# A change to a kernel

A Trainium2 kernel in raw Bass. Each change is traced through the code before it is run; then its result is given, and at the end why.

## The inputs

From the reference program:

~~~python
D_MODEL = 1024
BATCH = 1
SEQ = 256
DEPTH = 2
EPS = 1e-6
BLOCK_Q = 128
D_FF = 2816
GLA_HEADS = 4
GLA_DK = 64
GLA_DV = 128
GLA_GATE_RANK = 16
GLA_GATE_NORMALIZER = 16.0
GLA_CHUNK = 64
FOX_HEADS = 8
FOX_DH = 64
DSA_HEADS = 16
DSA_DH = 64
DSA_LATENT = 256
IDX_HEADS = 8
IDX_DIM = 64
TOPK_MAX = 256
T5_BUCKETS = 32
T5_MAX_DIST = 128
N_EVEN = (DEPTH + 1) // 2
N_ODD = DEPTH // 2
EVEN_SIZES = (GLA_HEADS * GLA_DK, GLA_HEADS * GLA_DK, GLA_HEADS * GLA_DV, GLA_HEADS * GLA_DV, GLA_GATE_RANK,
              FOX_HEADS * FOX_DH, FOX_HEADS * FOX_DH, FOX_HEADS * FOX_DH, FOX_HEADS)
ODD_SIZES = (DSA_HEADS * DSA_DH, DSA_LATENT, IDX_HEADS * IDX_DIM, IDX_DIM, IDX_HEADS)
D_IN_EVEN = sum(EVEN_SIZES)
D_IN_ODD = sum(ODD_SIZES)
EVEN_SPLITS = tuple(int(v) for v in np.cumsum(EVEN_SIZES)[:-1])
ODD_SPLITS = tuple(int(v) for v in np.cumsum(ODD_SIZES)[:-1])
D_MIX_EVEN = GLA_HEADS * GLA_DV + FOX_HEADS * FOX_DH
D_MIX_ODD = DSA_HEADS * DSA_DH
N_HEADS = 8
def setup_inputs(seed=0):
    out = dict(first_inputs(seed))
    for name, value in second_inputs(seed + 1).items():
        if name != "x":
            out[name + "_2"] = value
    return out
def setup_inputs(seed=0):
    import zlib
    import numpy as np
    out = dict(_drawn_inputs(seed))
    spreads = {}
    factors = {'gla_b_gate': 5.069,
     'gla_norm_g': 3.243,
     'mla_kv_norm_g': 8.0,
     'final_norm_g': 2.691,
     'conv_dw_b_2': 7.91,
     'conv_ln_g_2': 26.032,
     'conv_ln_b_2': 24.769}
    for name, (base, spread) in spreads.items():
        noise = np.random.default_rng([zlib.crc32(name.encode()), seed]).standard_normal(out[name].shape)
        drawn = base * np.exp(spread * noise) if base else spread * noise
        out[name] = __import__('jax').numpy.asarray(drawn.astype(out[name].dtype))
    for name, factor in factors.items():
        out[name] = (out[name] * factor).astype(out[name].dtype)
    return out
~~~

## The kernel

This version passes the check below. Parts that the changes do not touch are left out, as marked.

~~~python
import math
from contextlib import ExitStack
import numpy as np
import concourse.bass as bass
from concourse import mybir
ALU = mybir.AluOpType
ACT = mybir.ActivationFunctionType
F32 = mybir.dt.float32
F32R = mybir.dt.float32r
I32 = mybir.dt.int32
P = 128
T = 256
TB = T // P
D = 1024
KT = D // P
# ... lines 16 to 33 left out
ALPHA = 4 ** 0.25
RING = 4
AHEAD = 3
# ... lines 37 to 42 left out
DOWN = {"ffn": (8, 8, 6), "sq": (8, 8, 8, 8)}
FF_TILES = FF // P
FF2_TILES = FF2 // P
V_NORM, V_FINAL, V_GLA, V_MLA, V_MIXG, V_MIXB, V_FFNG, V_FFNB = 0, 48, 56, 57, 59, 75, 91, 107
V_DWB, V_CLNG, V_CLNB, V_ADA = 0, 8, 16, 24
# ... lines 48 to 78 left out
    for n, row, at in VECTORS:
# ... lines 80 to 98 left out
def weight_chunks(a):
    def columns(w, starts, width=256):
        return [tiles(w)[:, :, at:at + width] for at in starts]
# ... lines 102 to 126 left out
class Signal:
    def __init__(self, sem):
        self.sem, self.first, self.times, self.total = sem, {}, {}, 0
    def plan(self, stage, times):
        self.first[stage], self.times[stage] = self.total, times
        self.total += times
    def at(self, stage, n=None):
        return self.first[stage] + (self.times[stage] if n is None else n)
def build(nc, A, out, upto=None):
    ctx = ExitStack()
    def sb(name, shape, dt=F32):
        return ctx.enter_context(nc.sbuf_tensor(name, shape, dt))
    def signal(name):
        return Signal(ctx.enter_context(nc.semaphore(name)))
    STAGES = [("rms", "rms0"), ("ffn", "ffn0"), ("rms", "rms1"), ("even", "even"), ("rms", "rms2"), ("ffn", "ffn1"),
# ... lines 142 to 146 left out
    if upto is not None:
        STAGES = STAGES[:[s for _, s in STAGES].index(upto) + 1]
    KIND = {s: k for k, s in STAGES}
    CHUNKS_OF = {"ffn": 2 * FF_STEPS + 4 * len(DOWN["ffn"]), "sq": FF2_STEPS + 4 * len(DOWN["sq"]), "even": 16, "odd": 11, "mix": 26}
    base, n_chunks = {}, 0
    for kind, s in STAGES:
# ... lines 153 to 159 left out
    xn = sb("xn", [P, KT, T])
# ... lines 161 to 165 left out
    rstd = sb("rstd", [P, T])
    ident = sb("ident", [P, P])
    ones = sb("ones", [P, P])
    vecT = sb("vecT", [P, 4, P])
# ... lines 170 to 172 left out
    early = sb("early", [P, 1])
    nm = sb("nm", [P, 4, 2])
    rs = sb("rs", [P, 4, 2])
    ri = sb("ri", [P, 4, 2])
    cmask = sb("cmask", [P, 384])
    tri = sb("tri", [P, P])
    trib = sb("trib", [P, P], I32)
# ... lines 180 to 185 stand in the diff
    arena = sb("arena", [P, ARENA])
    hx = nc.alloc_sbuf_tensor_at("hx", [P, FF2_TILES, 2, T], F32R, offset=arena_at)
    class Carver:
        def __init__(self, at=0):
# ... lines 190 to 195 left out
    TWO = ("p (f t) -> p f t", {"f": 2})
# ... lines 197 to 204 left out
    qy = c.take(4 * T, "p (b t) -> p b t", b=4)
# ... lines 206 to 254 left out
    six, sixq = c.take(512, TWO[0], f=2), c.take(512, TWO[0], f=2)
# ... lines 256 to 270 left out
    yt = c.take(2 * 512, "p (b t) -> p b t", b=2)
    ptmp = c.take(2 * 2 * T, "p (b c t) -> p b c t", b=2, c=2)
    assert c.at <= FF2_TILES * 2 * T
    psum = ctx.enter_context(nc.psum_tensor("bank", [P, 8, 512], F32))
# ... lines 275 to 281 stand in the diff
    lo_made = signal("lo_made")
    chunk_used = signal("chunk_used")
    x_loaded = [signal(f"x_loaded{q}") for q in range(4)]
    vec_loaded = signal("vec_loaded")
    const_made = signal("const_made")
    x_ready = signal("x_ready")
    sq_made = signal("sq_made")
    stat_made = signal("stat_made")
    gate_scaled = signal("gate_scaled")
    silu_scaled = signal("silu_scaled")
    root_made = signal("root_made")
    early_sum = signal("early_sum")
    fold_step = signal("fold_step")
    four_folded = signal("four_folded")
# ... lines 296 to 301 stand in the diff
    inv_made = signal("inv_made")
    spread = signal("spread")
    rstd_made = signal("rstd_made")
    xn_made = signal("xn_made")
    xh_made = signal("xh_made")
    xl_made = signal("xl_made")
# ... lines 308 to 310 left out
    left_added = signal("left_added")
    tile_done = signal("tile_done")
# ... lines 313 to 347 left out
    ada_made = signal("ada_made")
# ... lines 349 to 353 left out
    rope_dve = signal("rope_dve")
    ao_made = signal("ao_made")
    cln_pe = signal("cln_pe")
# ... lines 357 to 363 stand in the diff
    x_of, xstage, heads_of = {}, "in", {}
    DEFERRED = [r for (k, r), (n, _) in zip(STAGES, STAGES[1:]) if k == "rms" and n in ("ffn", "odd")]
    for kind, s in STAGES:
        x_of[s] = xstage
        if kind == "rms":
            for g, n in ((sq_made, KT), (stat_made, 1), (root_made, 1), (rstd_made, 1)):
                g.plan(s, n)
# ... lines 371 to 395 left out
        if kind == "mod":
            for g in (xn_made, xh_made, xl_made):
                g.plan(s, KT)
        if kind == "mix":
            heads_of[s] = 8
            proj_out.plan(s, 18)
# ... lines 402 to 418 stand in the diff
        if kind in ("ffn", "sq"):
            steps = FF_STEPS if kind == "ffn" else FF2_STEPS
            right_out.plan(s, steps * (2 if kind == "ffn" else 1))
            if kind == "ffn":
                for g in (b_made, act_made, gate_scaled, silu_scaled):
                    g.plan(s, steps)
# ... lines 425 to 430 left out
    def xr(stage, k):
        src = x_of[stage]
        return x_ready.at(src, k + 1 if x_ready.times[src] == KT else k // 2 + 1)
    XL_FIRST = {"even": 1, "odd": 0}
    X_TILE = {"even": 4, "odd": 0, "mix0": 0, "mix1": 0}
    def gain(s, k):
        return vec(0, V_NORM + int(s[3:]) * KT + k)
    def flat(v):
# ... lines 439 to 444 stand in the diff
    EVEN = ["small", 0, "z", 1, "gk", 2, "G", 3, "decay", 4, 5, "kt", 6, "A", 7, "kv", 8, "o", 9, "norm", 10, "spread"]
    E_K, E_Q, E_V, E_G, F_Q, F_K, F_V = 0, 1, 2, 4, 6, 8, 10
    def heads(name, first=0, last=8):
# ... lines 448 to 460 left out
    def ada(l, part, k, plus_one=0):
        return adaT[:, l, plus_one, part * KT + k:part * KT + k + 1]
# ... lines 463 to 467 left out
    def of_heads(s, k):
        if KIND[s] == "mix":
            return xh[:, k, :], xl[:, k, :]
        first, rest, n = (ox, oy, 4) if s == "odd" else (ex, ey, 6)
        return tuple((first[:, k, i, :] if k < n else rest[:, k - n, i, :]) for i in range(2))
# ... lines 473 to 485 left out
    NEXT = {s: n for (_, s), (_, n) in zip(STAGES, STAGES[1:])}
# ... lines 487 to 543 left out
                sp.dma_start(ada_raw[:, slot, :], A["ada"][n + (24 * l + first), :, :]).then_inc(ada_loaded[slot].sem, 16)
# ... lines 545 to 593 left out
        for kind, s in STAGES:
# ... lines 595 to 629 left out
        for at in (0, 256):
# ... lines 631 to 700 left out
        for kind, s in STAGES:
# ... lines 702 to 712 left out
    def _(pe):
        def three(o, wa, wb, ma, mb, start, stop, **kw):
            pe.matmul(o, wa, ma, start=start, stop=False, **kw)
            pe.matmul(o, wa, mb, start=False, stop=False, **kw)
            return pe.matmul(o, wb, ma, start=False, stop=stop, **kw)
        def tile_of(c, k, m, n):
            at = slice(k * n + m * P, k * n + (m + 1) * P)
            return wh[:, c % RING, at], wl[:, c % RING, at]
        def pe_setup():
            pe.wait_ge(const_made.sem, N_CONST)
        def keep_clock(count, b=5):
            for _ in range(count):
                pe.matmul(bank[b][:, 0:P], ident[:, :], ident[:, :], start=True, stop=True)
        def pe_rms(s, at=bank[STAT][:, 0:T]):
# ... lines 727 to 735 left out
        def pe_early(s):
            pe.wait_ge(four_folded.sem, four_folded.at(s))
            pe.matmul(bank[STAT][:, 0:T], ones[:, :], six[:, 0, :], start=True, stop=False)
            for k in (4, 5):
                pe.wait_ge(x_ready.sem, xr(s, k))
                last = pe.matmul(bank[STAT][:, 0:T], ones[:, :], x[:, k, :], start=False, stop=(k == 5))
            last.then_inc(early_sum.sem, 1)
# ... lines 743 to 788 left out
        def pe_first_chunk(s, c, moving):
# ... lines 790 to 795 left out
            last.then_inc(chunk_used.sem, 1)
        def pe_first_two(s, c0, moving):
            for n in range(2):
# ... lines 799 to 801 left out
                for k, m in tiles:
                    if (n, k, m) == (0, 6, 0):
                        pe_rms(moving)
                    if n == 0 and m == 0:
                        pe.wait_ge(xl_made.sem, xl_made.at(moving, k + 1))
                    last = three(bank[4 + n][:, m * T:(m + 1) * T], *tile_of(c, k, m, T), xh[:, k, :], xl[:, k, :],
                                 start=(k == 0 and (m == 0 or n == 1)), stop=(k == KT - 1), skip_group_check=True)
                last.then_inc(chunk_used.sem, 1)
        def pe_chunk(s, n, c, tokens_out):
# ... lines 811 to 823 left out
            last.then_inc(chunk_used.sem, 1)
        def ready(s, k):
            return {"mix": 4 + 1 + k // 2, "even": 1 + max(0, k - 3), "odd": k + 1}[KIND[s]]
        def out_part(s, c0, ks, j):
            pe.wait_ge(lo_made.sem, c0 + j + 1)
            for m in range(2):
                for k in ks:
                    pe.wait_ge(xl_made.sem, xl_made.at(s, ready(s, k)))
                    last = three(bank[2 + j][:, m * T:(m + 1) * T], *tile_of(c0 + j, k, m, T), *of_heads(s, k),
                                 start=(k == 0 and m == 0), stop=(k == KT - 1), skip_group_check=True)
            if ks[0] > 0:
                last.then_inc(chunk_used.sem, 1)
        def pe_out(s, c0):
            if KIND[s] == "mix":
                pe.wait_ge(merged.sem, merged.at(s, 2))
            for ks in (range(0, 4), range(4, KT)):
                for j in range(2):
                    if ks[0] > 0 or KIND[s] == "mix":
                        out_part(s, c0, ks, j)
            for j in range(2, 4):
                c = c0 + j
# ... lines 845 to 859 stand in the diff
            q, k, v, _ = att_of(s)
            c0 = base[s]
            def last_values(m):
# ... lines 863 to 870 left out
                if m == 1:
                    last.then_inc(chunk_used.sem, 1)
# ... lines 873 to 896 left out
            def output(p):
                pe.wait_ge(proj_out.sem, proj_out.at(s, F_V + 1 + p // 2))
                pe.wait_ge(pt_out.sem, pt_out.at(s, 2 * p + 2))
                if p >= 2:
                    pe.wait_ge(xl_made.sem, xl_made.at(s, XL_FIRST[s] + p - 1))
# ... lines 902 to 1108 left out
        def pe_mix(s, moving):
# ... lines 1110 to 1171 left out
            for n in range(4):
                c, first = c0 + 18 + n, (0, 4, 2, 6)[n]
                pe.wait_ge(lo_made.sem, c + 1)
                pe.wait_ge(xl_made.sem, xl_made.at(s, 1 if n < 2 else 4))
                for m in range(4):
# ... lines 1177 to 1181 left out
                    for k in range(4):
                        if (n, m, k) == (0, 0, 3):
                            pe.wait_ge(xl_made.sem, xl_made.at(s, 2))
# ... lines 1185 to 1188 left out
                last.then_inc(chunk_used.sem, 1)
            pe_out(s, c0 + 22)
        def pe_ln(s):
            def columns(at, src, k, start, stop):
                for b in range(TB):
# ... lines 1194 to 1228 stand in the diff
            if kind == "rms":
                if s not in DEFERRED:
                    pe_rms(s)
                    keep_clock(15 if s == "final" else 13)
                moving = s
            if kind in ("ffn", "sq"):
# ... lines 1235 to 1246 left out
    def _(act):
        def hi(c):
            if c >= n_chunks:
                return
            act.wait_ge(loaded[c % RING].sem, 16 * (c // RING + 1))
            at = wide(c)
            act.activation(wh[:, c % RING, at], raw[:, c % RING, at], ACT.Copy).then_inc(hi_made.sem, 1)
        def act_squares(s, tiles):
            for k in tiles:
                if s == "rms0":
                    act.wait_ge(x_loaded[k // 2].sem, 16)
                else:
                    act.wait_ge(x_ready.sem, xr(s, k))
                act.activation(xn[:, k, :], x[:, k, :], ACT.Square).then_inc(sq_made.sem, 1)
        def fetch(func):
            act.activation(early[:, :], epsc[:, 0:1], func)
        def act_split(s, k):
            if s == "rms0":
                act.wait_ge(x_loaded[k // 2].sem, 16)
            else:
                act.wait_ge(x_ready.sem, xr(s, k))
            act.activation(xh[:, k, :], x[:, k, :], ACT.Identity, scale=gain(s, k)).then_inc(xh_made.sem, 1)
# ... lines 1269 to 1274 left out
        def act_root(s, at):
            act.wait_ge(stat_made.sem, stat_made.at(s))
            act.activation(root[:, :], at, ACT.Sqrt, scale=1.0 / D, bias=epsc[:, 0:1]).then_inc(root_made.sem, 1)
        def act_rms(s):
            if s in DEFERRED:
# ... lines 1280 to 1283 left out
                late = range(0 if s == "rms0" else 6, KT)
# ... lines 1285 to 1299 left out
            for k in range(KT):
                act.wait_ge(xn_made.sem, xn_made.at(s, k + 1))
                act.activation(xh[:, k, :], xn[:, k, :], ACT.Copy).then_inc(xh_made.sem, 1)
            hi(base[s] + 2)
        def act_ffn(s):
            n_in, steps = ffn_chunks(s)
            c0 = base[s]
            def step(st):
                c = c0 + n_in * st
                mine = slice(2 * st, 2 * st + 2)
                if n_in == 1:
                    act.wait_ge(chunk_used.sem, c + 1)
# ... lines 1312 to 1321 left out
                act.wait_ge(chunk_used.sem, c + 1)
# ... lines 1323 to 1328 left out
                act.wait_ge(chunk_used.sem, c + 2)
# ... lines 1330 to 1334 left out
                    act.wait_ge(c_loaded.sem, 16)
                    act.activation(csil[:, :], csil[:, :], ACT.Silu).then_inc(ada_summed.sem, 1)
            for st in range(steps):
# ... lines 1338 to 1351 stand in the diff
                    hi(c + AHEAD)
                if g >= 1 and j == 1:
                    act_split_early(NEXT[s], range(2 * g - 2, 2 * g))
                if KIND[s] == "sq" and (g, j) == (3, 0):
                    act_early_mean(NEXT[s])
                if KIND[s] == "sq" and (g, j) == (3, 1):
# ... lines 1358 to 1366 left out
        def act_out_of(s, n, c, func=ACT.Copy, pj=pj):
            act.wait_ge(chunk_used.sem, c + 1)
# ... lines 1369 to 1372 left out
        def act_pairs(s):
# ... lines 1374 to 1385 left out
            def upper(p):
                act.wait_ge(pv_made.sem, pv_made.at(s, 2 * p + 2))
                act.activation(of_heads(s, X_TILE[s] + p)[0], bank[p % 2][:, 0:T], ACT.Copy).then_inc(xh_made.sem, 1)
# ... lines 1389 to 1409 left out
        def act_even(s):
# ... lines 1411 to 1427 left out
            def decays():
# ... lines 1429 to 1435 left out
                for m in range(2):
                    for ch in range(4):
                        end = (ch + 1) * CH
                        act.activation(eke[:, m, end - CH:end], gs[:, m, end - CH:end], ACT.Exp, scale=-1.0,
                                       bias=gs[:, m, end - 1:end])
# ... lines 1441 to 1468 left out
        def act_odd(s):
# ... lines 1470 to 1480 left out
            def head_weights():
                act.wait_ge(mla_pe.sem, M_PE["widx"])
                act.activation(wixT.rearrange("p b h -> p (b h)"), bank[6][:, 0:16], ACT.Copy, scale=8 ** -0.5).then_inc(mla_act.sem, 1)
            def index(first):
                for h in range(first, first + 4):
# ... lines 1486 to 1488 left out
                    act.activation(rl[:, h % 2, :], bank[QUAD[h % 4]][:, 0:384], ACT.Relu, scale=SCALE).then_inc(mla_act.sem, 1)
# ... lines 1490 to 1493 left out
            def values():
                act.wait_ge(bias_loaded.sem, 16)
                act.activation(bias8, bias8, ACT.Copy, scale=8.0).then_inc(bias_scaled.sem, 1)
# ... lines 1497 to 1514 left out
        def act_rope():
            for dst, at in ((sinT, 1), (cosT, 3)):
                act.wait_ge(rope_made.sem, at)
                act.activation(dst, red, ACT.Sin).then_inc(rope_made.sem, 1)
        def act_mod(s, before):
            i = MODS.index(s)
            act.wait_ge(fold_made.sem, i // 2 + 1)
            for k in range(KT):
                act.wait_ge(xn_made.sem, xn_made.at(s, k + 1))
                act.activation(xh[:, k, :], xn[:, k, :], ACT.Identity, bias=fold[:, i, 1, k:k + 1]).then_inc(xh_made.sem, 1)
            if KIND[before] == "ln":
                act.activation(rstd[:, :], RSTD, ACT.Copy).then_inc(rstd_made.sem, 1)
            hi(base[s] + 2)
        def act_ln_bias(s):
# ... lines 1529 to 1537 stand in the diff
                act.wait_ge(ada_summed.sem, ada_summed.at("ffn3"))
            for step in MIX:
                if isinstance(step, int):
                    act_chunk(s, step, c0 + step, ACT.Sigmoid if step in (2, 3) else ACT.Copy, pm)
# ... lines 1542 to 1567 left out
            act.wait_ge(chunk_used.sem, c0 + 18)
            act.wait_ge(ao_made.sem, ao_made.at(s, 3))
            act.activation(xh[:, 0:3, :], ao[:, 0:3, :], ACT.Copy).then_inc(xh_made.sem, 1)
# ... lines 1571 to 1573 left out
            act.activation(xh[:, 3, :], ao[:, 3, :], ACT.Copy).then_inc(xh_made.sem, 1)
# ... lines 1575 to 1577 left out
            act.activation(flat(ctmp), flat(cacc), ACT.Square).then_inc(cln_act.sem, 1)
            act.wait_ge(cln_pe.sem, cln_pe.at(s, 2))
            act.activation(root[:, :], bank[7][:, 0:T], ACT.Sqrt, scale=1.0 / CW, bias=epsc[:, 1:2]).then_inc(cln_act.sem, 1)
            fetch(ACT.Silu)
            hi(c0 + 18 + AHEAD)
            for ct in range(CT):
                act.wait_ge(cln_dve.sem, cln_dve.at(s, 2 + ct))
                act.activation(ctmp[:, ct, :], cacc[:, ct, :], ACT.Silu, bias=vec(1, V_CLNB + 4 * l + ct)).then_inc(cln_act.sem, 1)
            for q in range(2):
                act.wait_ge(cln_act.sem, cln_act.at(s, 4 + 2 * q))
                act.activation(xh[:, 4 + 2 * q:6 + 2 * q, :], ctmp[:, 2 * q:2 * q + 2, :], ACT.Copy).then_inc(xh_made.sem, 1)
            hi(c0 + 19 + AHEAD)
            for i in range(4):
                if i == 2:
                    hi(c0 + 20 + AHEAD)
# ... lines 1593 to 1626 stand in the diff
            if s == STAGES[-1][1]:
                act_ln_bias(s)
        for kind, s in STAGES:
            if kind == "rms":
                act_rms(s)
            if kind in ("ffn", "sq"):
# ... lines 1633 to 1644 left out
    def _(dve):
        def lo(c):
            if c >= n_chunks:
                return
            dve.wait_ge(hi_made.sem, c + 1)
            at = wide(c)
# ... lines 1651 to 1656 stand in the diff
        both = rstd[:, :].unsqueeze(1).broadcast_to((P, 2, T))
        def out_of(s, n, b):
            dve.wait_ge(chunk_used.sem, base[s] + n + 1)
            dve.tensor_tensor(pj[:, n, :].rearrange("p (m t) -> p m t", m=2), bank[b].rearrange("p (m t) -> p m t", m=2), both,
                              ALU.mult).then_inc(proj_out.sem, 1)
        def dve_split(s, tiles):
            if s in DEFERRED:
                for k in tiles:
                    dve.wait_ge(xh_made.sem, xh_made.at(s, k + 1))
                    dve.scalar_tensor_tensor(out=xl[:, k, :], in0=x[:, k, :], scalar=gain(s, k), in1=xh[:, k, :].bitcast(F32),
                                             op0=ALU.mult, op1=ALU.subtract).then_inc(xl_made.sem, 1)
        def dve_root(s):
            dve.wait_ge(root_made.sem, root_made.at(s))
            dve.reciprocal(rstd[:, :], root[:, :]).then_inc(rstd_made.sem, 1)
        def dve_rms(s):
# ... lines 1672 to 1680 left out
            if s in DEFERRED:
                lo(base[s] + 2)
                if NEXT[s] == "odd":
                    dve_root(s)
                return
            dve_root(s)
            if s == "final":
# ... lines 1688 to 1694 stand in the diff
            lo(base[s] + 2)
        def dve_early(s):
# ... lines 1697 to 1708 stand in the diff
            dve.wait_ge(ada_loaded[n % 2].sem, ada_landed(s, n))
            for j in range(2):
                w = ada_raw[:, n % 2, j * D:(j + 1) * D]
# ... lines 1712 to 1714 left out
            col, bias = 2 * (first + n), V_ADA + 48 * l + 2 * (first + n)
            dve.tensor_tensor(adaT[:, l, 0, col:col + 2], dots[:, n % 2, :], vecT[:, 1, bias:bias + 2], ALU.add).then_inc(ada_biased.sem, 1)
        def dve_ffn(s):
            n_in, steps = ffn_chunks(s)
            c0 = base[s]
            def step(st):
# ... lines 1721 to 1735 left out
                if st == 0:
                    dve_root(NORM_OF[s])
                    dve.wait_ge(rstd_made.sem, rstd_made.at(NORM_OF[s]))
# ... lines 1739 to 1741 left out
                dve.tensor_tensor(ra, ra, both, ALU.mult).then_inc(gate_scaled.sem, 1)
                lo(c + AHEAD)
                dve.wait_ge(act_made.sem, act_made.at(s, st + 1))
                dve.tensor_tensor(fs, fs, both, ALU.mult).then_inc(silu_scaled.sem, 1)
# ... lines 1746 to 1760 left out
            if KIND[s] == "sq":
                dve.wait_ge(x_ready.sem, x_ready.at(x_of[s]))
            for g, j, c, _, _ in down_chunks(s):
                if j == len(DOWN[KIND[s]]) - 1:
                    for m in range(2):
                        dve.wait_ge(*((tile_done.sem, tile_done.at(s, g + 1)) if m == 0 else (chunk_used.sem, c + 1)))
                        k = 2 * g + m
                        if KIND[s] == "ffn":
# ... lines 1769 to 1778 stand in the diff
                        dve.scalar_tensor_tensor(out=x[:, k, :], in0=bank[2 * (g % 2) + m][:, T:2 * T], scalar=scale, in1=x[:, k, :],
                                                 op0=ALU.mult, op1=ALU.add).then_inc(x_ready.sem, 1)
                if c < last:
                    lo(c + AHEAD)
                if g >= 1 and j == 1:
                    dve_split(NEXT[s], range(2 * g - 2, 2 * g))
# ... lines 1785 to 1794 left out
        def dve_pairs(s, halves=None):
# ... lines 1796 to 1814 left out
            def rest(p):
                i = XL_FIRST[s] + p
                dve.wait_ge(xh_made.sem, xh_made.at(s, i + 1))
                high, low = of_heads(s, X_TILE[s] + p)
                dve.tensor_tensor(low, bank[p % 2][:, 0:T], high.bitcast(F32), ALU.subtract).then_inc(xl_made.sem, 1)
# ... lines 1820 to 1836 left out
        def dve_out(s, c0):
            for j in range(4):
                dve.wait_ge(chunk_used.sem, c0 + j + 1)
                xs = x[:, 2 * j:2 * j + 2, :].rearrange("p k t -> p (k t)")
# ... lines 1841 to 1845 left out
        def dve_even(s):
# ... lines 1847 to 1863 left out
            def decayed():
                dve.wait_ge(gla_act.sem, G_ACT["decays"])
                dve.wait_ge(proj_out.sem, proj_out.at(s, 2))
                flat = lambda v: v.rearrange("p m t -> p (m t)")
# ... lines 1868 to 1920 left out
        def dve_odd(s):
# ... lines 1922 to 1963 left out
            dve.wait_ge(rstd_made.sem, rstd_made.at("rms4"))
# ... lines 1965 to 1981 left out
        def dve_ada(s):
# ... lines 1983 to 1985 left out
            dve.tensor_scalar(adaT[:, l, 1, at], adaT[:, l, 0, at], 1.0, None, ALU.add).then_inc(ada_made.sem, 1)
        def dve_fold(l):
            norms = [((V_FINAL, None) if l == 0 else (V_FFNG, V_FFNB)), (V_MIXG + l * KT, V_MIXB + l * KT)]
            part = lambda n, plus_one: adaT[:, l, plus_one, n * KT:(n + 1) * KT]
            dve.wait_ge(ada_made.sem, 2 * l + 2)
            for n, (g, b) in enumerate(norms):
# ... lines 1992 to 1995 left out
                else:
                    link(dve.tensor_tensor(fold[:, i, 1, :], vecT[:, 0, b:b + KT], part(3 * n + 1, 1), ALU.mult))
                    last = dve.tensor_tensor(fold[:, i, 1, :], fold[:, i, 1, :], part(3 * n, 0), ALU.add)
            last.then_inc(fold_made.sem, 1)
        def dve_mod(s, before):
            i = MODS.index(s)
            dve.wait_ge(fold_made.sem, i // 2 + 1)
# ... lines 2003 to 2009 stand in the diff
                dve.wait_ge(xh_made.sem, xh_made.at(s, k + 1))
# ... lines 2011 to 2026 stand in the diff
            if last:
                dve.wait_ge(spread.sem, spread.at(s))
                dve.wait_ge(cen_made.sem, cen_made.at(s))
# ... lines 2030 to 2036 stand in the diff
                dve.wait_ge(ada_summed.sem, ada_summed.at("ffn3"))
            taps = [(j, ct) for j in range(CONV_K) for ct in range(2)] + [(j, ct) for j in range(POOL_TAPS, CONV_K) for ct in (2, 3)]
            def convolve(count):
                for j, ct in taps[:count]:
                    w, src = vec(2 + l, j * CT + ct), hpad[:, ct, j:j + T]
# ... lines 2042 to 2052 left out
                    if j == 0:
                        dve.wait_ge(glu_made.sem, glu_made.at(s))
                        dve.tensor_scalar(acc, src, w, vec(1, V_DWB + 4 * l + ct), ALU.mult, ALU.add).then_inc(conv_made.sem, 1)
# ... lines 2056 to 2116 left out
            for i, at in enumerate((slice(0, 3), slice(3, 4))):
                dve.wait_ge(xh_made.sem, xh_made.at(s, i + 1))
                dve.tensor_tensor(xl[:, at, :], ao[:, at, :], xh[:, at, :].bitcast(F32), ALU.subtract).then_inc(xl_made.sem, 1)
# ... lines 2120 to 2124 left out
            def gate_attention(n):
                dve.wait_ge(chunk_used.sem, c0 + 18 + n + 1)
# ... lines 2127 to 2130 left out
            def merge(n):
                dve.wait_ge(chunk_used.sem, c0 + 20 + n + 1)
                for q in range(2):
# ... lines 2134 to 2136 left out
                    dve.tensor_tensor(m, m, t, ALU.add).then_inc(merged.sem, 1)
                for i in (2 * n, 2 * n + 1):
                    dve.wait_ge(xh_made.sem, xh_made.at(s, 4 + i + 1))
                    at = slice(2 * i, 2 * i + 2)
                    dve.tensor_tensor(xl[:, at, :], xn[:, at, :], xh[:, at, :].bitcast(F32), ALU.subtract).then_inc(xl_made.sem, 1)
# ... lines 2142 to 2147 left out
            for q in range(2):
                dve.wait_ge(xh_made.sem, xh_made.at(s, 3 + q))
                dve.tensor_tensor(xl[:, 4 + 2 * q:6 + 2 * q, :], ctmp[:, 2 * q:2 * q + 2, :],
                                  xh[:, 4 + 2 * q:6 + 2 * q, :].bitcast(F32), ALU.subtract).then_inc(xl_made.sem, 1)
            lo(c0 + 18 + AHEAD)
            link(gate_attention(1))
            lo(c0 + 19 + AHEAD)
            merge(0)
            lo(c0 + 20 + AHEAD)
# ... lines 2157 to 2188 stand in the diff
            if kind == "rms":
                dve_rms(s)
            if kind in ("ffn", "sq"):
# ... lines 2192 to 2219 left out
~~~

## The check

Each version is built for the chip and then run in the instruction-level simulator with its race detector on. The run must end, and the outputs must be finite and agree with the reference within bounds. A version can fail by a data race, a semaphore race, a deadlock, NaN or inf, wrong values, a read of memory that it has not written, or a refusal by the build. The simulator fills memory that was never written with NaN and refuses most reads of bytes that still belong to an earlier tile.

## Change 1, to the kernel above

~~~diff
--- before.py
+++ after.py
@@ -180,6 +180,7 @@
     wsm = sb("wsm", [P, KT, 136])
     bfox = sb("bfox", [P, 1])
     csil = sb("csil", [P, D])
+    vecA = sb("vecA", [P, V_FFNB + 2 * KT - V_FINAL])
     dots = sb("dots", [P, 2, 2])
     even_const = sb("even_const", [P, 8 * P + 3 * T])
     arena_at = -(-nc.sbuf_base // 32) * 32
@@ -275,7 +276,7 @@
     bank = [psum[:, i, :] for i in range(8)]
     STAT = 6
     RSTD, LATE = bank[STAT][:, T:2 * T], bank[7][:, 0:T]
-    LATE_COLS, SQUARE_COLS = bank[STAT][:, 0:TB], bank[STAT][:, TB:2 * TB]
+    LATE_COLS, SQUARE_COLS = bank[5][:, 0:TB], bank[STAT][:, TB:2 * TB]
     QUAD = (0, 1, 4, 5)
     loaded = [signal(f"loaded{i}") for i in range(RING)]
     hi_made = signal("hi_made")
@@ -296,6 +297,8 @@
     six_folded = signal("six_folded")
     early_mean = signal("early_mean")
     late_sum = signal("late_sum")
+    late_cols = signal("late_cols")
+    vec_scaled = signal("vec_scaled")
     late_moved = signal("late_moved")
     dsq_made = signal("dsq_made")
     var_made = signal("var_made")
@@ -357,7 +360,6 @@
     cln_act = signal("cln_act")
     cln_dve = signal("cln_dve")
     merged = signal("merged")
-    y_out = signal("y_out")
     cen_made = signal("cen_made")
     ln_made = signal("ln_made")
     stored = signal("stored")
@@ -402,17 +404,15 @@
             glu_made.plan(s, 1)
             conv_made.plan(s, CONV_K * 2 + (CONV_K - POOL_TAPS) * 2)
             for g, n in ((rope_pe, 4), (rope_dve, 4), (ao_made, 4), (cln_pe, 2), (cln_act, 2 + CT), (cln_dve, 1 + CT),
-                         (xh_made, 2 + 2 + 4), (xl_made, 2 + 2 + 4), (merged, 4), (y_out, 4), (x_ready, 4)):
+                         (xh_made, 2 + 2 + 4), (xl_made, 2 + 2 + 4), (merged, 4), (tile_done, 1), (x_ready, KT)):
                 g.plan(s, n)
             xstage = s
         if kind == "ln":
-            for g, n in ((four_folded, 1), (six_folded, 1), (early_sum, 1), (early_mean, 1), (late_sum, 1), (late_moved, 1), (stat_made, 1), (dsq_made, 1), (var_made, 1), (root_made, 1),
-                         (inv_made, 1), (spread, 1), (cen_made, 4), (sq_made, 4), (rstd_made, int(s != STAGES[-1][1])), (ln_made, KT),
+            for g, n in ((four_folded, 1), (six_folded, 1), (early_sum, 1), (early_mean, 1), (late_sum, 1), (late_cols, 1), (late_moved, 1), (stat_made, 1), (dsq_made, 1), (var_made, 1), (root_made, 1),
+                         (inv_made, 1), (spread, 1), (cen_made, 3 + 4), (sq_made, 5), (rstd_made, int(s != STAGES[-1][1])), (ln_made, KT),
                          (x_ready, KT)):
                 g.plan(s, n)
             xstage = s
-        if kind == "sq":
-            y_out.plan(s, KT)
         if s in heads_of:
             for g in (score_made, ns_made, p_made, pn_made, pt_made, pt_out, pv_made):
                 g.plan(s, heads_of[s])
@@ -439,6 +439,10 @@
         return v.rearrange("p k t -> p (k t)")
     def vec(tile, row):
         return vecT[:, tile, row:row + 1]
+    def out_bank(s, j, m):
+        return bank[0 if KIND[s] == "mix" and (j, m) == (3, 0) else 2 + j % 2][:, m * T:(m + 1) * T]
+    def residual(s, row):
+        return vec(0, row) if s == STAGES[-1][1] else vecA[:, row - V_FINAL:row - V_FINAL + 1]
     G_PE = {n: i + 1 for i, n in enumerate(["z", "G", "kt", "A", "kv", "o", "ostat", "ospread"])}
     G_ACT = {n: i + 1 for i, n in enumerate(["glow", "z", "lnz", "lnf", "gs", "decays", "keT", "osq", "oroot", "orstd"])}
     G_DVE = {n: i + 1 for i, n in enumerate(["fz", "zabs", "fabs", "gk", "fsum", "decayed", "A", "state", "oinv", "o"])}
@@ -845,15 +849,17 @@
                 pe.wait_ge(lo_made.sem, c + 1)
                 if j >= 2:
                     if KIND[s] == "mix":
-                        pe.wait_ge(y_out.sem, y_out.at(s, j - 1))
+                        pe.wait_ge(x_ready.sem, x_ready.at(s, 2 * (j - 1)))
                     else:
                         pe.wait_ge(x_ready.sem, x_ready.at(s, j - 1))
                 for m in range(2):
-                    if KIND[s] == "mix" and j == 3 and m == 1:
-                        pe_early(NEXT[s])
                     for k in range(KT):
-                        last = three(bank[2 + j % 2][:, m * T:(m + 1) * T], *tile_of(c, k, m, T), *of_heads(s, k),
+                        if KIND[s] == "mix" and (j, m, k) == (3, 0, 4):
+                            pe_early(NEXT[s])
+                        last = three(out_bank(s, j, m), *tile_of(c, k, m, T), *of_heads(s, k),
                                      start=(k == 0), stop=(k == KT - 1))
+                    if KIND[s] == "mix" and (j, m) == (3, 0):
+                        last.then_inc(tile_done.sem, 1)
                 last.then_inc(chunk_used.sem, 1)
         def pe_pairs(s):
             pairs = heads_of[s] // 2
@@ -1194,35 +1200,30 @@
                     last = pe.matmul(at[:, b:b + 1], src[:, k, b * P:(b + 1) * P], ones[:, 0:1], start=(start and b == 0), stop=stop,
                                      skip_group_check=True)
                 return last
-            def first_six(start):
-                pe.wait_ge(six_folded.sem, six_folded.at(s))
-                return columns(SQUARE_COLS, sixq, 0, start, False)
-            folded_first = s[3] == "b"
-            if folded_first:
-                first_six(True)
-            keep_clock(6)
-            for k in (6, 7):
-                pe.wait_ge(x_ready.sem, xr(s, k))
-                last = pe.matmul(LATE, ones[:, :], x[:, k, :], start=(k == 6), stop=(k == 7))
-            last.then_inc(late_sum.sem, 1)
-            for k in (6, 7):
-                columns(LATE_COLS, x, k, k == 6 and not folded_first, k == 7)
-            if not folded_first:
+            keep_clock(4)
+            pe.wait_ge(x_ready.sem, xr(s, 6))
+            pe.matmul(LATE, ones[:, :], x[:, 6, :], start=True, stop=False)
+            columns(LATE_COLS, x, 6, True, False)
+            pe.wait_ge(six_folded.sem, six_folded.at(s))
+            columns(SQUARE_COLS, sixq, 0, False, False)
+            if s[3] == "a":
                 pe.wait_ge(sq_made.sem, sq_made.at(s, 3))
                 for k in (4, 5):
                     columns(SQUARE_COLS, xn, k, False, False)
-                first_six(False)
             pe.wait_ge(sq_made.sem, sq_made.at(s, 4))
-            for k in (6, 7):
-                last = columns(SQUARE_COLS, xn, k, False, k == 7)
-            last.then_inc(stat_made.sem, 1)
-            keep_clock(6)
+            columns(SQUARE_COLS, xn, 6, False, False)
+            pe.wait_ge(x_ready.sem, xr(s, 7))
+            pe.matmul(LATE, ones[:, :], x[:, 7, :], start=False, stop=True).then_inc(late_sum.sem, 1)
+            columns(LATE_COLS, x, 7, False, True).then_inc(late_cols.sem, 1)
+            pe.wait_ge(sq_made.sem, sq_made.at(s, 5))
+            columns(SQUARE_COLS, xn, 7, False, True).then_inc(stat_made.sem, 1)
+            keep_clock(4)
             pe.wait_ge(inv_made.sem, inv_made.at(s))
             for b in range(TB):
                 last = pe.matmul(RSTD[:, b * P:(b + 1) * P], col[:, 2, b:b + 1].broadcast_to((P, P)), ident[:, :], start=True, stop=True)
             last.then_inc(spread.sem, 1)
             if s != STAGES[-1][1]:
-                keep_clock(7)
+                keep_clock(6)
         pe_setup()
         moving = None
         for (_, before), (kind, s) in zip([(None, None)] + STAGES, STAGES):
@@ -1338,14 +1339,6 @@
                 step(st)
             last = base[s] + CHUNKS_OF[KIND[s]] - 1
             for g, j, c, _, _ in down_chunks(s):
-                if KIND[s] == "sq" and j == len(DOWN["sq"]) - 1:
-                    for m in range(2):
-                        act.wait_ge(*((tile_done.sem, tile_done.at(s, g + 1)) if m == 0 else (chunk_used.sem, c + 1)))
-                        k = 2 * g + m
-                        if k >= 4:
-                            act.wait_ge(left_added.sem, left_added.at(s, k - 3))
-                        act.activation(qy[:, k % 4, :], bank[2 * (g % 2) + m][:, 0:T], ACT.Identity,
-                                       scale=ada(int(s[2:]), 5, k, 1)).then_inc(y_out.sem, 1)
                 if g >= 1 and j == 0 and KIND[NEXT[s]] == "rms":
                     act_squares(NEXT[s], range(2 * g - 2, 2 * g))
                 if c < last:
@@ -1529,9 +1522,10 @@
             if s == "final":
                 return
             l, b = int(s[2]), V_MIXB if s[3] == "a" else V_FFNB
+            act.wait_ge(vec_scaled.sem, 1)
             for k in range(KT):
                 act.wait_ge(ln_made.sem, ln_made.at(s, k + 1))
-                act.activation(x[:, k, :], x[:, k, :], ACT.Identity, bias=vec(0, b + KT * l + k)).then_inc(x_ready.sem, 1)
+                act.activation(x[:, k, :], x[:, k, :], ACT.Identity, bias=residual(s, b + KT * l + k)).then_inc(x_ready.sem, 1)
         def act_mix(s):
             l, c0 = int(s[3:]), base[s]
             if s == "mix0":
@@ -1593,34 +1587,26 @@
                 act.wait_ge(merged.sem, merged.at(s, i + 1))
                 act.activation(xh[:, 2 * i:2 * i + 2, :], xn[:, 2 * i:2 * i + 2, :], ACT.Copy).then_inc(xh_made.sem, 1)
             hi(c0 + 21 + AHEAD)
-            act.wait_ge(ada_made.sem, 2 * l + 2)
-            act_scaled(s, c0 + 22, l, 2)
-        def act_scaled(s, c0, l, part):
-            for j in range(4):
-                act.wait_ge(chunk_used.sem, c0 + j + 1)
-                if j >= 2:
-                    act.wait_ge(x_ready.sem, x_ready.at(s, j - 1))
-                for m in range(2):
-                    last = act.activation(yt[:, j % 2, m * T:(m + 1) * T], bank[2 + j % 2][:, m * T:(m + 1) * T], ACT.Identity,
-                                          scale=ada(l, part, 2 * j + m, 1))
-                last.then_inc(y_out.sem, 1)
-                if j < 3:
-                    hi(c0 + j + AHEAD)
+            act_mix_out(s, c0 + 22)
+        def act_mix_out(s, c0):
+            for j in range(3):
+                hi(c0 + j + AHEAD)
                 if j == 2:
                     act_early_mean(NEXT[s])
-                    act_square(NEXT[s], 0)
-            for q in (1, 2):
-                act_square(NEXT[s], q)
+                    for q in range(3):
+                        act_square(NEXT[s], q)
         def act_early_mean(s):
             act.wait_ge(early_sum.sem, early_sum.at(s))
             act.activation(rstd[:, :], bank[STAT][:, 0:T], ACT.Copy, scale=1.0 / (6 * P)).then_inc(early_mean.sem, 1)
             fetch(ACT.Sqrt)
         def act_square(s, q):
-            act.wait_ge(cen_made.sem, cen_made.at(s, q + 1)) if q < 3 else act.wait_ge(x_ready.sem, xr(s, 7))
+            act.wait_ge(cen_made.sem, cen_made.at(s, q + 1))
             act.activation(xn[:, 2 * q:2 * q + 2, :], x[:, 2 * q:2 * q + 2, :], ACT.Square).then_inc(sq_made.sem, 1)
         def act_ln(s):
-            act_square(s, 3)
-            act.wait_ge(stat_made.sem, stat_made.at(s))
+            for k in (6, 7):
+                act.wait_ge(x_ready.sem, xr(s, k))
+                act.activation(xn[:, k, :], x[:, k, :], ACT.Square).then_inc(sq_made.sem, 1)
+            act.wait_ge(late_cols.sem, late_cols.at(s))
             act.activation(dsq[:, :], LATE_COLS, ACT.Square, scale=1.0 / D).then_inc(dsq_made.sem, 1)
             act.wait_ge(var_made.sem, var_made.at(s))
             act.activation(col[:, 1, :], col[:, 0, :], ACT.Sqrt, bias=epsc[:, 1:2]).then_inc(root_made.sem, 1)
@@ -1651,6 +1637,7 @@
             dve.tensor_tensor(wl[:, c % RING, at], raw[:, c % RING, at], wh[:, c % RING, at].bitcast(F32), ALU.subtract).then_inc(lo_made.sem, 1)
         def dve_setup():
             dve.wait_ge(vec_loaded.sem, 16)
+            dve.tensor_scalar(vecA[:, :], vecT[:, 0, V_FINAL:V_FFNB + 2 * KT], ALPHA, None, ALU.mult).then_inc(vec_scaled.sem, 1)
         def xrest(s, k):
             dve.wait_ge(xh_made.sem, xh_made.at(s, k + 1))
             dve.tensor_tensor(xl[:, k, :], xn[:, k, :], xh[:, k, :].bitcast(F32), ALU.subtract).then_inc(xl_made.sem, 1)
@@ -1688,7 +1675,7 @@
                 return
             dve.wait_ge(rstd_made.sem, rstd_made.at(s))
             for k in range(KT):
-                scaled(xn, V_NORM + int(s[3:]) * KT, k).then_inc(xn_made.sem, 1)
+                scaled(xn, gain(s, k), k).then_inc(xn_made.sem, 1)
                 if k >= 1:
                     xrest(s, k - 1)
             xrest(s, KT - 1)
@@ -1697,12 +1684,12 @@
             dve.wait_ge(early_mean.sem, early_mean.at(s))
             both = rstd[:, :].unsqueeze(1).broadcast_to((P, 2, T))
             late = x[:, 6:8, :]
-            dve.scalar_tensor_tensor(out=late, in0=both, scalar=-1.0 / ALPHA, in1=late, op0=ALU.mult, op1=ALU.add).then_inc(late_moved.sem, 1)
+            dve.scalar_tensor_tensor(out=late, in0=both, scalar=-1.0, in1=late, op0=ALU.mult, op1=ALU.add).then_inc(late_moved.sem, 1)
             for q in range(3):
                 xs = x[:, 2 * q:2 * q + 2, :]
                 dve.tensor_tensor(xs, xs, both, ALU.subtract).then_inc(cen_made.sem, 1)
         def scaled(dst, gain, k, rstd=rstd[:, :]):
-            return dve.scalar_tensor_tensor(out=dst[:, k, :], in0=x[:, k, :], scalar=vec(0, gain + k), in1=rstd,
+            return dve.scalar_tensor_tensor(out=dst[:, k, :], in0=x[:, k, :], scalar=gain, in1=rstd,
                                             op0=ALU.mult, op1=ALU.mult)
         def ada_dots(s, n):
             l, first = ADA_OF[s]
@@ -1769,10 +1756,9 @@
                             dve.scalar_tensor_tensor(out=x[:, k, :], in0=bank[2 * (g % 2) + m][:, 0:T], scalar=0.5, in1=x[:, k, :],
                                                      op0=ALU.mult, op1=ALU.add).then_inc(left_added.sem, 1)
                         else:
-                            dve.wait_ge(y_out.sem, y_out.at(s, k + 1))
                             if k == 6:
                                 dve.wait_ge(late_moved.sem, late_moved.at(NEXT[s]))
-                            dve.scalar_tensor_tensor(out=x[:, k, :], in0=x[:, k, :], scalar=ALPHA, in1=qy[:, k % 4, :],
+                            dve.scalar_tensor_tensor(out=x[:, k, :], in0=bank[2 * (g % 2) + m][:, 0:T], scalar=ada(int(s[2:]), 5, k, 1), in1=x[:, k, :],
                                                      op0=ALU.mult, op1=ALU.add).then_inc(left_added.sem, 1)
                         scale = 0.5 if KIND[s] == "ffn" else ada(int(s[2:]), 5, k, 1)
                         dve.wait_ge(left_added.sem, left_added.at(s, k + 1))
@@ -2003,7 +1989,6 @@
             src = RSTD if KIND[before] == "ln" else rstd[:, :]
             if KIND[before] == "ln":
                 dve.wait_ge(spread.sem, spread.at(before))
-                dve.wait_ge(cen_made.sem, cen_made.at(before))
             else:
                 dve.wait_ge(rstd_made.sem, rstd_made.at(before))
             def rest(k):
@@ -2011,16 +1996,21 @@
                 dve.scalar_tensor_tensor(out=xl[:, k, :], in0=xn[:, k, :], scalar=fold[:, i, 1, k:k + 1], in1=xh[:, k, :].bitcast(F32),
                                          op0=ALU.add, op1=ALU.subtract).then_inc(xl_made.sem, 1)
             for k in range(KT):
+                if KIND[before] == "ln":
+                    dve.wait_ge(cen_made.sem, cen_made.at(before, 3 + k // 2 + 1))
                 dve.scalar_tensor_tensor(out=xn[:, k, :], in0=x[:, k, :], scalar=fold[:, i, 0, k:k + 1], in1=src,
                                          op0=ALU.mult, op1=ALU.mult).then_inc(xn_made.sem, 1)
                 if k >= 1:
                     rest(k - 1)
+                if KIND[before] == "ln" and k in (0, 1):
+                    dve_centred(before, 2 + k)
             rest(KT - 1)
             lo(base[s] + 2)
         def dve_ln_gain(s):
             if s == "final":
+                dve.wait_ge(vec_scaled.sem, 1)
                 for k in range(KT):
-                    scaled(x, V_FINAL, k).then_inc(x_ready.sem, 1)
+                    scaled(x, residual(s, V_FINAL + k), k).then_inc(x_ready.sem, 1)
                 return
             l, g = int(s[2]), V_MIXG if s[3] == "a" else V_FFNG
             last = s == STAGES[-1][1]
@@ -2030,7 +2020,7 @@
             else:
                 dve.wait_ge(rstd_made.sem, rstd_made.at(s))
             for k in range(KT):
-                scaled(x, g + KT * l, k, RSTD if last else rstd[:, :]).then_inc(ln_made.sem, 1)
+                scaled(x, residual(s, g + KT * l + k), k, RSTD if last else rstd[:, :]).then_inc(ln_made.sem, 1)
         def dve_mix(s):
             l, c0 = int(s[3:]), base[s]
             if s == "mix0":
@@ -2157,32 +2147,40 @@
             merge(1)
             lo(c0 + 21 + AHEAD)
             dve.wait_ge(x_ready.sem, x_ready.at(x_of[s]))
+            dve.wait_ge(ada_made.sem, 2 * l + 2)
             for j in range(4):
-                dve.wait_ge(y_out.sem, y_out.at(s, j + 1))
-                xs = flat(x[:, 2 * j:2 * j + 2, :])
-                dve.scalar_tensor_tensor(out=xs, in0=xs, scalar=ALPHA, in1=yt[:, j % 2, :], op0=ALU.mult, op1=ALU.add).then_inc(x_ready.sem, 1)
                 if j < 3:
+                    dve.wait_ge(chunk_used.sem, c0 + 22 + j + 1)
+                for m in range(2):
+                    if j == 3:
+                        dve.wait_ge(*((tile_done.sem, tile_done.at(s)) if m == 0 else (chunk_used.sem, c0 + 26)))
+                    k = 2 * j + m
+                    dve.scalar_tensor_tensor(out=x[:, k, :], in0=out_bank(s, j, m), scalar=ada(l, 2, k, 1), in1=x[:, k, :],
+                                             op0=ALU.mult, op1=ALU.add).then_inc(x_ready.sem, 1)
+                if j < 2:
                     lo(c0 + 22 + j + AHEAD)
                 if j == 2:
                     dve_early(NEXT[s])
                     dve.wait_ge(late_moved.sem, late_moved.at(NEXT[s]))
+                    lo(c0 + 22 + j + AHEAD)
+        def dve_centred(s, q):
+            dve.wait_ge(sq_made.sem, sq_made.at(s, q + 1 if q < 3 else 5))
+            xs = x[:, 2 * q:2 * q + 2, :]
+            dve.scalar_tensor_tensor(out=xs, in0=LATE.unsqueeze(1).broadcast_to((P, 2, T)), scalar=-1.0 / D, in1=xs,
+                                     op0=ALU.mult, op1=ALU.add).then_inc(cen_made.sem, 1)
         def dve_ln(s):
             dve.wait_ge(late_sum.sem, late_sum.at(s))
-            def centred(q):
-                xs = x[:, 2 * q:2 * q + 2, :]
-                return dve.scalar_tensor_tensor(out=xs, in0=LATE.unsqueeze(1).broadcast_to((P, 2, T)), scalar=-1.0 / D, in1=xs,
-                                                op0=ALU.mult, op1=ALU.add)
-            for q in range(3):
-                dve.wait_ge(sq_made.sem, sq_made.at(s, q + 1))
-                centred(q)
+            dve_centred(s, 0)
             dve.wait_ge(stat_made.sem, stat_made.at(s))
             dve.wait_ge(dsq_made.sem, dsq_made.at(s))
             dve.scalar_tensor_tensor(out=col[:, 0, :], in0=SQUARE_COLS, scalar=1.0 / D, in1=dsq[:, :], op0=ALU.mult,
                                      op1=ALU.subtract).then_inc(var_made.sem, 1)
+            dve_centred(s, 1)
             dve.wait_ge(root_made.sem, root_made.at(s))
             dve.reciprocal(col[:, 2, :], col[:, 1, :]).then_inc(inv_made.sem, 1)
-            centred(3).then_inc(cen_made.sem, 1)
             if s == STAGES[-1][1]:
+                dve_centred(s, 2)
+                dve_centred(s, 3)
                 dve_ln_gain(s)
         dve_setup()
         for (_, before), (kind, s) in zip([(None, None)] + STAGES, STAGES):
~~~

### Trace

1. Hunks in order.
 - New SBUF `vecA` [P, 75], 300 bytes per partition.
 - `LATE_COLS` moves from bank 6 columns 0:2 to bank 5 columns 0:2. `SQUARE_COLS` stays in bank 6, columns 2:4.
 - Signals `late_cols` and `vec_scaled` appear; `y_out` goes.
 - Plans: mix gets `tile_done` 1 and `x_ready` 8; ln gets `cen_made` 7, `sq_made` 5, `late_cols` 1.
 - Helpers `out_bank` (bank 0 for mix (3,0)) and `residual`.
 - `pe_out`: waits on `x_ready`, and `pe_early` moves inside tile (3,0).
 - `pe_ln`: reordered around tiles 6 and 7.
 - ACT: scaled evacuations removed; `act_mix_out`, per-tile squares and `late_cols` wait added.
 - DVE: `vecA` made in setup, `scaled` takes an AP, mean factor -1.0, PSUM-fed residual adds, centring spread into `dve_mod`.

2. `vecA`. `vecT[:, 0, V_FINAL:V_FFNB + 2 * KT]` is columns 48 to 122, 75 wide, matching the tile. The write follows `vec_loaded`. ACT waits `vec_scaled` 1 before using the bias. In the final-norm branch DVE also waits it; in the other gain branch the printed DVE lines do not. Does that branch read it first? For a last stage of kind ln `residual` returns `vecT`; otherwise the `final` branch has waited already. Indices reach 107+15-48 = 74. Closed.

3. Scaling by ALPHA. The stored x now carries ALPHA times the residual, so the adds drop `scalar=ALPHA`, and the late correction goes from `-1.0 / ALPHA` to `-1.0`. `dve_mod` reads centred x before the gain, with `fold` built from `vecT`, so its input is unscaled. The last ln uses plain `vecT`. The algebra is consistent.

4. The sq residual. DVE still waits `tile_done` for m=0 and `chunk_used` c+1 for m=1, then reads bank `2 * (g % 2) + m` directly. `left_added` precedes the second add. The `ada` scalar was already used on DVE for the second half. The removed ACT waits guarded only ACT's own read and `qy` slots, apart from a `chunk_used` wait that also preceded `hi(c + AHEAD)`. `hi` waits only `loaded`; the ffn path has no `chunk_used` wait there, so the guard must lie with the load, whose lines are left out. No verdict rests on it.

5. `pe_out` for mix. j=0 fills bank 2, j=1 bank 3. j=2 waits `x_ready` 2, set by the adds of x[0], x[1], which read bank 2. j=3 waits 4, set by the reads of bank 3. Tile (3,0) goes to bank 0 and (3,1) to bank 3, columns 256:512. May DVE read bank 0 while PE writes bank 3? Different banks, so no collision. At (3,0,4) `pe_early` needs `x_ready` 6; DVE gives that after chunk c0+24, which PE finished. `lo` of chunk c0+25 is issued at j=0. Then ACT makes `early_mean`, DVE finishes `dve_early`, and PE completes (3,0) and increments `tile_done`. No cycle.

6. Counts of the spread centring. `dve_early` gives `cen_made` 1 to 3. `dve_ln` gives 4 and 5, before `dve_mod` k=0 and k=2. `dve_centred(before, 2)` after k=0 gives 6, needed at k=4; `dve_centred(before, 3)` after k=1 gives 7, needed at k=6. ACT's `sq_made` is 3 from `act_square` and then 4 and 5 for tiles 6 and 7; q=3 waits 5. Closed.

7. `pe_ln` and bank 6 bits. Is `columns(SQUARE_COLS, sixq, 0, False, False)` preceded by a clearing write? The last bank 6 group is `pe_early`, writing `bank[STAT][:, 0:T]` with `start=True` first. By the Trainium skill's PSUM page a starting matmul clears the bank's bits and then sets them for the columns it writes, here 0 to 255. Columns 2:4 lie inside. The former code cleared them through `first_six(True)` or through the starting `LATE_COLS` matmul, both in bank 6. The new `columns(LATE_COLS, x, 6, True, False)` starts in bank 5, and the `LATE` start is in bank 7. So the square sums add onto the early sums of tokens 2 and 3. The variance gets a spurious term: a value fault, with no deadlock.

8. `pe_ln` and bank 5. `keep_clock(count, b=5)` writes `bank[b][:, 0:P]` with `start=True`, that is bank 5 columns 0:128. These contain `LATE_COLS`, columns 0:2. The first `keep_clock(4)` precedes the columns and is harmless to them. Then PE issues:
 - `columns(LATE_COLS, x, 7, False, True).then_inc(late_cols.sem, 1)`,
 - a wait on `sq_made` 5 and the last square columns, with `stat_made`,
 - `keep_clock(4)`,
 - only then `pe.wait_ge(inv_made.sem, inv_made.at(s))`.

9. ACT's reader is `act.activation(dsq[:, :], LATE_COLS, ACT.Square, scale=1.0 / D)`, after `late_cols`. Does anything hold the second `keep_clock(4)` behind this read? `sq_made` 5 is incremented by the square of tile 7, which ACT issues before the `dsq` activation, so it does not cover `dsq`. `dsq_made` is waited only by DVE. PE's next dependency that includes it is `inv_made`, through `var_made` and `root_made`, and that wait stands after the clock matmuls. Thus the PE write and the ACT read of bank 5 columns 0:2 are unordered.

10. Could the old code have had the same overlap? There `LATE_COLS` sat in bank 6 and the clock matmuls in bank 5, so they were disjoint. The move creates the overlap. The same PSUM page says TensorE writing and ScalarE reading one bank and quadrant at once collide, even at different columns; here the columns coincide too. If PE wins, the identity product replaces the late sums.

11. Remaining places. `LATE` in bank 7 is read by `dve_centred` during `dve_mod`; later PE use of bank 7 lies in lines left out. The `vecA` growth of 300 bytes is small. The new DVE operands take one PSUM tensor each plus an SBUF pointer scalar, which the engine accepts. Any other reference to `y_out` would sit in lines left out and is not assumed.

12. Weighing. Two faults stand: the uncleared square columns, seen only when outputs are compared, and the unordered bank 5 write against the `dsq` read, present at each ln stage. The missing edge exists whatever the timing, and the detector meets it during the run, before any comparison. The forecast is a data race on bank 5 between `keep_clock` and `LATE_COLS`, with wrong values as the fallback.

Verdict before the run: it fails with a data race (chance of passing: 4 in 100).

### Result

The version failed with a data race.

~~~text
PsumBankConflict: PSUM bank conflict (core 0): Activation READ(bank) and the earlier PE WRITE(bank) both use PSUM bank 5, partitions 0-31, and nothing orders them: the earlier instruction is PE instruction #7258 and engine Activation is only synchronized with PE instructions through #7252.
Prior Instruction I-9032 :  PE Matmult out=[dt.float32@bank_set+2560:[[4096, 128], [1, 128]]] in=[dt.float32@ident_set:[[128, 128], [1, 128]], dt.float32@ident_set:[[128, 128], [1, 128]]] start_tensor_calc=True stop_tensor_calc=True tile_size=(128, 128) tile_position=(0, 0) 
Current Instruction I-14177 : ACT Activation wait:S[late_cols]>=1 out=[dt.float32@dsq_set:[[2, 128], [1, 2]]] in=[dt.float32@bank_set+2560:[[4096, 128], [1, 2]], 0, 0.0009765625, 0] func=ActivationFunctionType.Square  update:S[dsq_made]++1
~~~

## Trying a fix

Steps 8 and 9 found it: PE #7258 is a matmul of the second `keep_clock(4)` at `bank_set+2560`; the Activation is the `dsq` read, ordered only through #7252. PE must wait for `dsq_made` first. Step 7's missing clear in bank 6 needs `start` on `sixq`.

~~~diff
--- before.py
+++ after.py
@@ -1206,5 +1206,5 @@
             columns(LATE_COLS, x, 6, True, False)
             pe.wait_ge(six_folded.sem, six_folded.at(s))
-            columns(SQUARE_COLS, sixq, 0, False, False)
+            columns(SQUARE_COLS, sixq, 0, True, False)
             if s[3] == "a":
                 pe.wait_ge(sq_made.sem, sq_made.at(s, 3))
@@ -1218,4 +1218,5 @@
             pe.wait_ge(sq_made.sem, sq_made.at(s, 5))
             columns(SQUARE_COLS, xn, 7, False, True).then_inc(stat_made.sem, 1)
+            pe.wait_ge(dsq_made.sem, dsq_made.at(s))
             keep_clock(4)
             pe.wait_ge(inv_made.sem, inv_made.at(s))
~~~

The wait orders the bank 5 clock matmuls after the ACT read. `dsq` needs only `late_cols` and earlier squares, so no cycle forms, and no count changes. The `sixq` start clears bank 6 after the early mean was read; both square columns then overwrite and later tiles add. Bank 7 reads now run into `dve_mod`, and left-out PE lines may conflict there. That and the removed ACT waits are the remaining risks, smaller than the chance of a pass. Chance of passing: 77 in 100.

The patched version passed the check.

The run confirms that the patched version passes in the simulator; it was not run on a chip. The `dsq_made` wait cures the conflict, because the clock matmuls now follow ACT's read. It gives up their overlap with that read, which moving the filler to a bank with no open reader could keep. The `sixq` start was not run alone, so it is not proven separately.

## Why change 1 failed

The rule is from the Trainium skill's PSUM page: accesses by two engines to one bank and quadrant must be ordered.

Before the change `LATE_COLS` was in bank 6. ACT read it after `stat_made`, and the next PE write to that bank, `RSTD`, waited on `inv_made`, which follows `dsq`.

On a chip an overlap raises `PSUM_COLLISION` with wrong reads, or the identity product replaces the sums, so harm is possible (not run).

The trace in hindsight. The forecast was right, by the true cause: steps 8 and 9 decided it.

The second fault, in step 7, stays in the code of the failing version: no printed start in bank 6 comes between `pe_early` and the square columns, though some PE lines of the sq stages are left out. The patched version has it no more, since `columns(SQUARE_COLS, sixq, 0, True, False)` starts the group.

Step 2 rested on the stage order, partly left out, and step 4 on the load's lines, also left out; step 11 left bank 7's later users open. The pass showed no fault at these places.

To carry over. When a PSUM result is moved to another bank, list every access to that bank in the same quadrants, default-argument filler matmuls such as `keep_clock` included, and check that any two of them by different engines are ordered, reads against reads too. Check also which `start=True` used to clear the bits of the bank it left.
